# A change to a kernel

A Trainium2 kernel in Tile for eight cores. Each change is traced through the code before it is run; then its result is given, and at the end why.

## The inputs

From the reference program:

~~~python
D_MODEL = 1024
BATCH = 1
SEQ = 2048
DEPTH = 1
N_MEM = 256
MIX_WIDTH = D_MODEL
CONV_WIDTH = MIX_WIDTH // 2
CONV_GROUPS = 8
CONV_K = 3
GLA_HEADS = 4
GLA_DV = (MIX_WIDTH - CONV_WIDTH) // GLA_HEADS
GLA_DK = GLA_DV // 2
GLA_K_TOTAL = GLA_HEADS * GLA_DK
GLA_V_TOTAL = GLA_HEADS * GLA_DV
GLA_LOWRANK = 16
GLA_GATE_NORM = 16.0
GLA_CHUNK = 64
XA_HEADS = 4
XA_HEAD_DIM = D_MODEL // XA_HEADS
D_FF = 4 * D_MODEL
EPS = 1e-6
SPLITS = [CONV_WIDTH, CONV_WIDTH, CONV_WIDTH,
          GLA_K_TOTAL, GLA_K_TOTAL, GLA_V_TOTAL, GLA_V_TOTAL,
          GLA_LOWRANK, GLA_LOWRANK]
W_IN_COLS = int(sum(SPLITS))
kernel_name = "hybrid_conv_gla_memxattn_encoder_block"
_drawn_inputs = setup_float32
def setup_float32(seed: int = 0) -> dict:
    key = jax.random.key(0)
    ks = jax.random.split(key, 24)
    L, D = DEPTH, D_MODEL
    nrm = lambda k, shape, fan_in: jax.random.normal(k, shape, jnp.float32) * (fan_in ** -0.5)
    gain = lambda k, shape: 1.0 + 0.01 * jax.random.normal(k, shape, jnp.float32)
    bias = lambda k, shape: 0.1 * jax.random.normal(k, shape, jnp.float32)
    return {
        "x": jax.random.normal(ks[0], (BATCH, SEQ, D), jnp.float32),
        "mem": jax.random.normal(ks[1], (BATCH, N_MEM, D), jnp.float32),
        "mix_norm": gain(ks[2], (L, D)),
        "w_in": nrm(ks[3], (L, D, W_IN_COLS), D),
        "conv_w": nrm(ks[4], (L, CONV_K, CONV_WIDTH), CONV_K),
        "conv_norm": gain(ks[5], (L, CONV_WIDTH)),
        "w_af": nrm(ks[6], (L, GLA_LOWRANK, GLA_K_TOTAL), GLA_LOWRANK),
        "b_af": bias(ks[7], (L, GLA_K_TOTAL)),
        "w_ab": nrm(ks[8], (L, GLA_LOWRANK, GLA_K_TOTAL), GLA_LOWRANK),
        "b_ab": bias(ks[9], (L, GLA_K_TOTAL)),
        "gla_norm": gain(ks[10], (L, GLA_DV)),
        "w_out": nrm(ks[11], (L, MIX_WIDTH, D), MIX_WIDTH),
        "xa_norm": gain(ks[12], (L, D)),
        "mem_norm": gain(ks[13], (L, D)),
        "w_xq": nrm(ks[14], (L, D, D), D),
        "w_xkv": nrm(ks[15], (L, D, 2 * D), D),
        "w_xo": nrm(ks[16], (L, D, D), D),
        "mlp_norm": gain(ks[17], (L, D)),
        "w_up": nrm(ks[18], (L, D, D_FF), D),
        "w_down": nrm(ks[19], (L, D_FF, D), D_FF),
        "final_norm": gain(ks[20], (D,)),
    }
def setup_float32(seed=0):
    import zlib
    import numpy as np
    out = dict(_drawn_inputs(seed))
    spreads = {}
    factors = {'mix_norm': 4.293,
     'conv_norm': 8.0,
     'b_af': 5.133,
     'b_ab': 4.993,
     'gla_norm': 8.0,
     'xa_norm': 8.0,
     'mem_norm': 8.0,
     'mlp_norm': 7.247,
     'final_norm': 5.925}
    for name, (base, spread) in spreads.items():
        noise = np.random.default_rng([zlib.crc32(name.encode()), seed]).standard_normal(out[name].shape)
        drawn = base * np.exp(spread * noise) if base else spread * noise
        out[name] = __import__('jax').numpy.asarray(drawn.astype(out[name].dtype))
    for name, factor in factors.items():
        out[name] = (out[name] * factor).astype(out[name].dtype)
    return out
def setup_inputs():
    return {k: jnp.asarray(v).astype(jnp.bfloat16) for k, v in setup_float32(0).items()}
~~~

## The kernel

This version passes the check below. Parts that the changes do not touch are left out, as marked.

~~~python
import numpy as np
import concourse.bass as bass
import concourse.tile as tile
from concourse import mybir
from concourse.libnrt import PhysicalAddress, get_dma_mask_from_physical, logical_to_physical_core_id
BF = mybir.dt.bfloat16
F32 = mybir.dt.float32
FH = mybir.dt.float16
AF = mybir.ActivationFunctionType
OP = mybir.AluOpType
AX = mybir.AxisListType
ET = mybir.EngineType
EPS = 1e-6
NENG = 8
GROUPS = [list(range(8))]
def input_shard_spec():
    r = ("core_a", "core_b", "hbm")
    return {
        "x": (None, r, None),
        "w_xkv": (None, None, r),
        "w_xq": (None, r, None),
        "w_xo": (None, None, r),
    }
def bcast(ap, n):
    return ap.unsqueeze(len(ap.shape)).to_broadcast(list(ap.shape) + [n])
def kernel(tc, ins, outs):
    nc = tc.nc
    V, S, G, PE = nc.vector, nc.scalar, nc.gpsimd, nc.tensor
# ... lines 29 to 55 left out
    W = {k: ins[k][0].rearrange("(k p) n -> p k n", p=128)
         for k in ("w_in", "w_out", "w_xkv", "w_xo", "w_up", "w_down")}
    from contextlib import ExitStack
    with ExitStack() as es:
        cst = es.enter_context(tc.tile_pool(name="cst", bufs=1))
        wp = es.enter_context(tc.tile_pool(name="wp", bufs=6))
        big = es.enter_context(tc.tile_pool(name="big", bufs=1))
        wk = es.enter_context(tc.tile_pool(name="wk", bufs=2))
        ps = es.enter_context(tc.tile_pool(name="ps", bufs=8, space=bass.MemoryType.PSUM))
        es.enter_context(tc.manual_schedule(engines={ET.PE, ET.Activation, ET.DVE, ET.Pool, ET.SP}))
        def psum(shape, dt=F32, name="bank"):
            return ps.tile(shape, dt, tag="bank", name=name)
        xt = big.tile([128, 2, 1024], BF, tag="k4", bufs=8, name="xt")
        ck = cst.tile([128, 898], mybir.dt.uint16, name="ck")
        S.preload_act_table_set("natural_log_exp_and_others")
        idh = ck[:, 0:128].bitcast(FH)
        ident, ones, blk1 = (ck[:, i * 128:i * 128 + 128].bitcast(BF) for i in (1, 2, 3))
        maskt = ck[:, 512:640]
        cum = [ck[:, 640 + dd * 128:768 + dd * 128].bitcast(FH) for dd in range(2)]
        halves = ck[:, 896:898].bitcast(FH)
        for b in range(2):
            nc.sync.dma_start(out=xt[:, b, :], in_=x[b * 128:b * 128 + 128, :])
        nc.sync.dma_start(out=ck[:], in_=t_cst[:])
        prow = cst.tile([8, 128], BF, name="prow")
        prow2 = cst.tile([24, 128], BF, name="prow2")
        prow3 = cst.tile([25, 128], BF, name="prow3")
        def rows(ap1d):
            return ap1d.rearrange("(k p) -> k p", p=128)
        S.dma_start(out=prow[0:8, :], in_=rows(ins["mix_norm"][0]))
        wab = cst.tile([33, 512], BF, name="wab")
        V.memset(wab[:], 0.0)
        epst = cst.tile([128, 1], F32, name="epst")
        V.memset(epst[:], EPS)
        lnst = cst.tile([128, 1], F32, name="lnst")
        V.memset(lnst[:], -float(np.log(16.0)))
        S.dma_start(out=wab[0:16, 0:256], in_=ins["w_af"][0])
        S.dma_start(out=wab[16:32, 256:512], in_=ins["w_ab"][0])
        rallf = big.tile([128, 8, 264], F32, tag="k8a", name="rall")
        rall = rallf[:].bitcast(BF)
        kva = big.tile([128, 8, 512], FH, tag="k8b", name="kva")
        wqk = big.tile([128, 8, 1024], BF, tag="k16a", name="wqk")
        vwo = big.tile([128, 8, 8, 128], BF, name="vwo")
        halg = big.tile([128, 8, 16], FH, name="halg")
        ex = ExitStack()
        cc = ex.enter_context(tc.collective(replica_groups=GROUPS, shared_outs=[rallf[:], kva[:], halg[:], wqk[:], vwo[:]], sems=5))
        def share(dst, src, i):
            inc = cc.remote_dma_broadcast_einops(dst, src, remote_sem=cc.sems[i], repeat="R p f -> S p R f")
            cc.wait_inc(cc.sems[i], inc, acquire=[dst])
        off = 0
        G.dma_start(out=wab[32:33, 0:256], in_=ins["b_af"][0:1, :])
        G.dma_start(out=wab[32:33, 256:512], in_=ins["b_ab"][0:1, :])
        pmt = cst.tile([128, 48], F32, name="pmt")
        for nm, n in (("mem_norm", 8), ("conv_w", 12), ("conv_norm", 4), ("gla_norm", 1), ("xa_norm", 8), ("mlp_norm", 8), ("final_norm", 8)):
            src = ins[nm][0] if nm != "final_norm" else ins[nm][:]
            if nm == "conv_w":
                src = src.rearrange("j d -> (j d)")
            G.dma_start(out=prow2[off:off + n, :] if off < 24 else prow3[off - 24:off - 24 + n, :], in_=rows(src))
            off += n
            if nm == "conv_norm":
                G.dma_start(out=pmt[:], in_=t_pm[bass.ds(pid, 1), :, :].rearrange("a p f -> (a p) f"))
        def wchunk(key, k0, k1, c0, c1, eng=nc.sync):
            n = (k1 - k0) * (c1 - c0)
            t = wp.tile([128, n], BF, tag="w", name="w_" + key)
            v = t[:].rearrange("p (k n) -> p k n", k=k1 - k0)
            eng.dma_start(out=v, in_=W[key][:, k0:k1, c0:c1])
            return v
        wlr = cst.tile([128, 8, 32], BF, name="wlr")
        nc.sync.dma_start(out=wlr[:], in_=W["w_in"][:, :, 3072:3104])
        w_qk = wchunk("w_in", 0, 8, 1536, 2048)
        memt = big.tile([128, 2, 1024], BF, tag="k4", bufs=8, name="memt")
        nc.sync.dma_start(out=memt[:], in_=mem.rearrange("(b p) d -> p b d", p=128))
        w_v = wchunk("w_in", 0, 8, 2048, 2560)
        wkv = cst.tile([128, 8, 256], BF, name="wkv")
        wqs = big.tile([128, 1024], BF, name="wqs")
        wos = big.tile([128, 8, 128], BF, name="wos")
        cfk = cst.tile([128, 32], F32, name="cfk")
        V.memset(cfk[:], 1.0)
        V.memset(cfk[:, 0:32:8], 0.0)
        warm = cst.tile([128, 512], BF, name="warm")
        V.memset(warm[:], 0.0)
        pw = psum([128, 512])
        def warm_up(n):
            for i in range(n):
                PE.matmul(pw[:], lhsT=warm[:, 0:128], rhs=warm[:], start=True, stop=True)
        warm_up(9)
        gf = cst.tile([128, 64], F32, name="gf")
        g_mix, g_mem, g_conv, g_gla = gf[:, 0:8], gf[:, 12:20], gf[:, 32:36], gf[:, 36:37]
        g_xa, g_mlp, g_fin = gf[:, 37:45], gf[:, 45:53], gf[:, 53:61]
        def sumsq(xap, n, width, on_act):
            junk = wk.tile([128, 1024], BF, tag="w2k", name="junk", bufs=6)
            ss = wk.tile([128, 1], F32, tag="ss", name="ss", bufs=4)
            if on_act:
                S.activation(junk[:n, :width], xap, AF.Square, accum_out=ss[:n])
            else:
                V.scalar_tensor_tensor(junk[:n, :width], xap, 1.0, xap, OP.mult, OP.mult, accum_out=ss[:n])
            return ss
        def rstd(ss, n, width):
            S.activation(ss[:n], ss[:n], AF.Ln, scale=1.0 / width, bias=epst[:n])
            S.activation(ss[:n], ss[:n], AF.Exp, scale=-0.5)
        def trans_T(xs):
            pa_, pb_ = psum([128, 5, 128], FH), psum([128, 3, 128], FH)
            for k in range(8):
                PE.transpose(pa_[:, k, :] if k < 5 else pb_[:, k - 5, :], xs[:, k * 128:k * 128 + 128], idh)
            return pa_, pb_
        def evac_T(p, dst, g, n=5):
            V.tensor_tensor(dst[:, 0:n, :], p[0][:], bcast(g[:, 0:n], 128), OP.mult)
            for k in range(n, 8):
                S.activation(dst[:, k, :], p[1][:, k - n, :], AF.Copy, scale=g[:, k:k + 1])
        hT = big.tile([128, 8, 258], FH, tag="k4", bufs=8, name="hT")
        ss0 = sumsq(xt[:, 0, :], 128, 1024, True)
        ss1 = sumsq(xt[:, 1, :], 128, 1024, False)
        p_g = psum([128, 8], BF)
        PE.transpose(p_g[:], prow[:], ident[0:8, 0:8])
        p_gm = p_g
        payf = big.tile([128, 264], F32, name="pay")
        lr = big.tile([33, 256], BF, name="lr")
        V.memset(lr[32:33, :], 1.0)
        V.memset(payf[:, 260:264], 0.0)
        warm_up(2)
        rstd(ss0, 128, 1024)
        rstd(ss1, 128, 1024)
        xs_, px = [], []
        for b, ss in ((0, ss0), (1, ss1)):
            xs = wk.tile([128, 128], FH, tag="w1k", name="xs", bufs=8)
            V.tensor_scalar(xs[:], idh, ss[:], None, OP.mult)
            px.append([psum([128, n, 128]) for n in ((4, 4) if b == 0 else (4, 2, 2))])
            for k in range(8):
                PE.matmul(px[b][k // 4][:, k % 4, :] if b == 0 or k < 6 else px[b][2][:, k - 6, :], lhsT=xt[:, b, k * 128:k * 128 + 128],
                          rhs=xs[:], start=True, stop=True)
        warm_up(5)
        V.tensor_copy(gf[:, 0:8], p_gm[:])
        evac_T(px[0], hT[:, :, 1:129], g_mix, 4)
        V.tensor_tensor(hT[:, 0:4, 129:257], px[1][0][:], bcast(g_mix[:, 0:4], 128), OP.mult)
        V.tensor_tensor(hT[:, 4:6, 129:257], px[1][1][:], bcast(g_mix[:, 4:6], 128), OP.mult)
        for k in (6, 7):
            S.activation(hT[:, k, 129:257], px[1][2][:, k - 6, :], AF.Copy, scale=g_mix[:, k:k + 1])
        hal = big.tile([128, 8, 2], FH, name="hal")
        G.tensor_copy(hal[:], hT[:, :, 1:257:255])
        share(halg[:], hal[:].rearrange("p k s -> p (k s)"), 2)
        def proj(p_ap, w, c0, n, rhs, nk=8):
            for k in range(nk):
                PE.matmul(p_ap, lhsT=w[:, k, c0:c0 + n], rhs=rhs(k), start=(k == 0), stop=(k == nk - 1))
        own = lambda k: hT[:, k, 1:257]
        full = lambda k: hT[:, k, :]
        plr = psum([32, 256])
        proj(plr[:], wlr, 0, 32, own)
        S.copy(lr[0:32, :], plr[:])
        S.dma_start(out=wkv[:], in_=W["w_xkv"])
        w_cu = wchunk("w_in", 0, 8, 1024, 1536, S)
# ... lines 205 to 210 left out
        for b in range(2):
            PE.matmul(pz[b][:], lhsT=lr[:, b * 128:b * 128 + 128], rhs=wab[:], start=True, stop=True)
        gw = wp.tile([128, 4, 512], F32, tag="w", name="gw")
        la, mn = gw[:, 0:2, :], gw[:, 2:4, :]
        lah = big.tile([128, 2, 512], FH, tag="u2", name="lah")
        proj(pk[:, 1, :], w_qk, 384, 128, own)
        mss = [None, None]
        V.tensor_scalar(mn[:, 1, :], pz[1][:], 0.0, None, OP.min)
        S.activation(la[:, 0, :], pz[0][:], AF.Abs)
        V.tensor_scalar(mn[:, 0, :], pz[0][:], 0.0, None, OP.min)
        S.activation(la[:, 1, :], pz[1][:], AF.Abs)
        S.activation(la[:, 0, :], la[:, 0, :], AF.Exp, scale=-1.0)
        S.activation(la[:, 1, :], la[:, 1, :], AF.Exp, scale=-1.0)
        mss[0] = sumsq(memt[:, 0, :], 128, 1024, False)
        S.activation(la[:, 0, :], la[:, 0, :], AF.Ln, bias=1.0)
        S.activation(la[:, 1, :], la[:, 1, :], AF.Ln, bias=1.0)
        for b in range(2):
            V.tensor_tensor(lah[:, b, :], mn[:, b, :], la[:, b, :], OP.subtract)
        mss[1] = sumsq(memt[:, 1, :], 128, 1024, False)
        kT = big.tile([128, 2, 256], FH, name="kT")
        qT = big.tile([128, 2, 256], FH, name="qT")
        S.copy(kT[:], pk[:])
        pq = psum([128, 2, 256])
        for t in range(2):
            proj(pq[:, t, :], w_qk, t * 128, 128, own)
        vt = big.tile([128, 2, 512], FH, name="vt")
        pv_ = [psum([128, 512]) for b in range(2)]
        def vproj(b, k0, k1):
            for k in range(k0, k1):
                PE.matmul(pv_[b][:], lhsT=hT[:, k, 1 + b * 128:129 + b * 128], rhs=w_v[:, k, :], start=(k == 0), stop=(k == 7))
# ... lines 241 to 243 left out
        for dd in range(2):
            for t in range(2):
                for b in range(2):
                    fs = slice(dd * 256 + t * 128, dd * 256 + t * 128 + 128)
                    PE.matmul(ppc[dd][:, t * 2 + b, :], lhsT=lah[:, b, fs], rhs=cum[dd], start=True, stop=True)
                    PE.matmul(phs[:, dd * 4 + t * 2 + b, :], lhsT=lah[:, b, fs], rhs=halves, start=True, stop=True)
        ek = big.tile([128, 4, 256], F32, tag="k4", bufs=8, name="ek")
        eq = big.tile([128, 4, 256], F32, tag="k4", bufs=8, name="eq")
        kd = big.tile([128, 4, 256], BF, name="kd")
        qd = big.tile([128, 4, 256], BF, name="qd")
        kd8 = kd[:].rearrange("p i (b t) -> p (i b) t", b=2)
        a12 = cst.tile([128, 8, 2], F32, name="a12")
        a1, a2 = a12[:, :, 0], a12[:, :, 1]
        dcy = cst.tile([128, 8], F32, name="dcy")
        hs_ = cst.tile([128, 8, 2], F32, name="hs_")
        def edir(dst, dd, sign):
            S.activation(dst[:, dd * 2:dd * 2 + 2, :].rearrange("p a b -> p (a b)"), ppc[dd][:].rearrange("p a b -> p (a b)"),
                         AF.Exp, scale=s16 * sign * (1 - 2 * dd))
        for dd in range(2):
            edir(ek, dd, -1)
            V.tensor_tensor(kd[:, dd * 2:dd * 2 + 2, :], kT[:], ek[:, dd * 2:dd * 2 + 2, :], OP.mult)
        S.copy(hs_[:], phs[:])
        S.activation(a12[:], hs_[:], AF.Exp, scale=s16)
        rstd(mss[0], 128, 1024)
        rstd(mss[1], 128, 1024)
        mxs = []
        for b in range(2):
            xs = wk.tile([128, 1024], FH, tag="w2k", name="xs", bufs=6)
            V.tensor_scalar(xs[:], memt[:, b, :], mss[b][:], None, OP.mult)
            mxs.append(xs)
        V.tensor_tensor(dcy[:], a1, a2, OP.mult)
        vproj(0, 4, 8)
        vproj(1, 0, 8)
        kdt = big.tile([128, 8, 128], BF, tag="v2", name="kdt")
        pkt = [psum([128, 4, 128], BF) for dd in range(2)]
        for i in range(8):
            PE.transpose(pkt[i // 4][:, i % 4, :], kd8[:, i, :], ident)
        S.copy(vt[:, 0, :], pv_[0][:])
        S.copy(kdt[:, 4:8, :], pkt[1][:])
        S.copy(vt[:, 1, :], pv_[1][:])
        V.tensor_copy(kdt[:, 0:4, :], pkt[0][:])
        mT = big.tile([128, 8, 256], FH, tag="k4", bufs=8, name="mT")
        p_g = psum([128, 24], BF)
        PE.transpose(p_g[:], prow2[:], ident[0:24, 0:24])
        pm_ = [trans_T(mxs[0])]
        V.tensor_copy(gf[:, 12:36], p_g[:])
        S.activation(qT[:], pq[:], AF.Copy, scale=0.125)
        evac_T(pm_[0], mT[:, :, 0:128], g_mem)
        for dd in range(2):
            edir(eq, dd, 1)
        U = big.tile([128, 8, 128], F32, tag="k4", bufs=8, name="U")
# ... lines 295 to 314 left out
        hsel = big.tile([128, 2, 8, 8], F32, name="hsel")
# ... lines 316 to 324 left out
        G.dma_start(out=wqs[:], in_=ins["w_xq"][0])
        G.dma_start(out=wos[:], in_=W["w_xo"])
        pm_.append(trans_T(mxs[1]))
        evac_T(pm_[1], mT[:, :, 128:256], g_mem)
        yT = big.tile([128, 8, 256], FH, tag="k4", bufs=8, name="yT")
        conv_yc = [None, None]
        def conv_mm(t, fill=()):
            fill = iter(fill)
            def step(n=2):
                for _, f in zip(range(n), fill):
                    f()
            pcu = psum([128, 258])
            proj(pcu[:], w_cu, t * 128, 128, full)
            cu = wk.tile([128, 258], FH, tag="w1k", name="cu", bufs=8)
# ... lines 339 to 341 left out
            hp = wk.tile([128, 258], F32, tag="w1k", name="hp", bufs=8)
            V.tensor_tensor(hp[:], pcc[:], cu[:], OP.mult)
            step()
            acc = wk.tile([128, 256], F32, tag="w1k", name="acc", bufs=8)
# ... lines 346 to 353 left out
            if t % 2 == 0:
                conv_yc[t // 2] = wk.tile([128, 2, 256], F32, tag="w2k", name="yc", bufs=6)
            V.tensor_tensor(conv_yc[t // 2][:, t % 2, :], pcb[:], acc[:], OP.mult)
        csq = [None, None]
        def conv_sq(h):
            yc = conv_yc[h]
            sq = wk.tile([128, 2, 256], BF, tag="w1k", name="sq", bufs=8)
            S.activation(sq[:], yc[:], AF.Square)
            csq[h] = sq
        def conv_norm(h):
            yc, sq = conv_yc[h], csq[h]
            pss = psum([128, 512])
            PE.matmul(pss[:], lhsT=blk1, rhs=sq[:].rearrange("p a b -> p (a b)"), start=True, stop=True)
            l = wk.tile([128, 2, 256], F32, tag="w2k", name="rl", bufs=6)
            lf = l[:].rearrange("p a b -> p (a b)")
            S.activation(lf, pss[:], AF.Ln, scale=1.0 / 64, bias=epst[:])
            S.activation(lf, lf, AF.Exp, scale=-0.5)
            for t2 in range(2):
                t = h * 2 + t2
                V.scalar_tensor_tensor(yT[:, t, :], yc[:, t2, :], g_conv[:, t:t + 1], l[:, t2, :], OP.mult, OP.mult)
        def mem_kv():
            kv = big.tile([128, 512], FH, name="kv")
            pkm = psum([128, 2, 256])
            for t in range(2):
                proj(pkm[:, t, :], wkv, t * 128, 128, lambda k: mT[:, k, :])
            S.copy(kv[:], pkm[:].rearrange("p t m -> p (t m)"))
            share(kva[:], kv[:], 1)
        kT_ = lambda j: kva[:, j // 2, (j % 2) * 256:(j % 2) * 256 + 256]
        vT_ = lambda j, mt: kva[:, 4 + j // 2, (j % 2) * 256 + mt * 128:(j % 2) * 256 + mt * 128 + 128]
        wqT = big.tile([128, 8, 128], BF, name="wqT")
        def wq_T():
            p = psum([128, 8, 128], BF)
            for k in range(8):
                PE.transpose(p[:, k, :], wqs[:, k * 128:k * 128 + 128], ident)
            S.copy(wqT[:], p[:])
        def fold_qk():
            o = big.tile([128, 1024], BF, tag="u2", name="wqko")
            for hp in range(2):
                p = psum([128, 2, 256])
                for e in range(2):
                    for kk in range(2):
                        j = (hp * 2 + e) * 2 + kk
                        PE.matmul(p[:, e, :], lhsT=wqT[:, j, :], rhs=kT_(j), start=(kk == 0), stop=(kk == 1))
                S.copy(o[:, hp * 512:hp * 512 + 512], p[:].rearrange("p a b -> p (a b)"))
            share(wqk[:], o[:], 3)
        pvo = []
        def fold_vo():
            for hp in range(2):
                p = psum([128, 4, 128])
                for i in range(4):
                    h, mt = hp * 2 + i // 2, i % 2
                    for kk in range(2):
                        PE.matmul(p[:, i, :], lhsT=vT_(h * 2 + kk, mt), rhs=wos[:, h * 2 + kk, :], start=(kk == 0), stop=(kk == 1))
                pvo.append(p)
        def share_vo():
            o = big.tile([128, 8, 128], BF, tag="v2", name="vwoo")
            for hp in range(2):
                V.tensor_copy(o[:, hp * 4:hp * 4 + 4, :], pvo[hp][:])
            share(vwo[:].rearrange("p r t n -> p r (t n)"), o[:].rearrange("p t n -> p (t n)"), 4)
        sg = big.tile([128, 4, 256], FH, name="sg")
        def gate(h):
            pg = psum([128, 2, 256])
            for t2 in range(2):
                proj(pg[:, t2, :], w_g, (h * 2 + t2) * 128, 128, own)
            e_ = wk.tile([128, 2, 256], F32, tag="w2k", name="eg", bufs=6)
            S.activation(e_[:], pg[:], AF.Exp, scale=-1.0)
            S.activation(e_[:], e_[:], AF.Ln, bias=1.0)
            S.activation(e_[:], e_[:], AF.Exp, scale=-1.0)
            V.scalar_tensor_tensor(sg[:, h * 2:h * 2 + 2, :], pg[:], g_gla, e_[:], OP.mult, OP.mult)
        po = [None, None]
        def intra(e):
# ... lines 425 to 431 left out
            at = wk.tile([128, 2, 2, 128], FH, tag="w1k", name="at", bufs=8)
# ... lines 433 to 436 left out
        def intra_o(e, ats):
            po[e] = psum([128, 2, 2, 128], name=f"po{e}")
            for b in range(2):
                for t in range(2):
                    h = t * 2 + e
                    first = b == 0 and t == 0
                    PE.matmul(po[e][:, t, b, :], lhsT=vt[:, b, h * 128:h * 128 + 128], rhs=ats[:, b, t, :],
                              start=first, stop=False, skip_group_check=not first)
        Sst = big.tile([128, 4, 128], F32, name="Sst")
        Sb = big.tile([128, 8, 128], BF, name="Sb")
        wgt = cst.tile([128, 32], F32, name="wgt")
        def weights():
            lall = cst.tile([128, 32], F32, name="lall")
            incl = cst.tile([128, 32], F32, name="incl")
# ... lines 451 to 454 left out
            V.tensor_tensor(lall3, ld.rearrange("p j i -> p i j"), pm3, OP.mult)
            V.tensor_tensor_scan(incl[:], cfk[:], lall[:], 0.0, OP.mult, OP.add)
            V.tensor_tensor(lall3[:, 0:2, :], incl3[:, 0:2, 7:8].to_broadcast([128, 2, 8]), incl3[:, 0:2, :], OP.subtract)
            V.tensor_tensor(lall3[:, 2:4, :], incl3[:, 2:4, :], lall3[:, 2:4, :], OP.subtract)
            S.activation(wgt[:], lall[:], AF.Exp, scale=s16)
            V.tensor_tensor(wgt[:], wgt[:], pmt[:, 0:32], OP.mult)
        def diags(i):
            def one(n, j):
                (V if i < 2 else G).tensor_scalar(dgw[:, i * 7 + n, :], idh, wgt[:, i * 8 + j:i * 8 + j + 1], None, OP.mult)
            return [lambda n=n, j=j: one(n, j) for n, j in enumerate(range(0, 7) if i < 2 else range(1, 8))]
        pS = []
        def combine():
            for dd in range(2):
                p = psum([128, 2, 128])
                pS.append(p)
                for t in range(2):
                    i = dd * 2 + t
                    for n, j in enumerate(range(0, 7) if i < 2 else range(1, 8)):
                        PE.matmul(p[:, t, :], lhsT=dgw[:, i * 7 + n, :], rhs=rall[:, j, i * 128:i * 128 + 128],
                                  start=(n == 0), stop=(n == 6))
        def states(dd):
            ssc = a1 if dd == 0 else a2
            for t in range(2):
                i = dd * 2 + t
                n0 = i * 2 if dd == 0 else i * 2 + 1
                V.scalar_tensor_tensor(Sst[:, i, :], pS[dd][:, t, :], dcy[:, n0:n0 + 1], U[:, n0, :], OP.mult, OP.add)
            for t in range(2):
                i = dd * 2 + t
                n0, n1 = (i * 2, i * 2 + 1) if dd == 0 else (i * 2 + 1, i * 2)
                S.activation(Sb[:, n0, :], pS[dd][:, t, :], AF.Copy, scale=ssc[:, n0:n0 + 1])
                V.tensor_scalar(Sb[:, n1, :], Sst[:, i, :], ssc[:, n1:n1 + 1], None, OP.mult)
        def inter(e):
            sl = slice(e * 64, e * 64 + 64)
            for b in range(2):
                for t in range(2):
                    for dd in range(2):
                        PE.matmul(po[e][:, t, b, :], lhsT=Sb[sl, dd * 4 + t * 2 + b, :],
                                  rhs=qd[sl, dd * 2 + t, b * 128:b * 128 + 128], start=False, stop=(dd == 1),
                                  skip_group_check=not (b == 0 and t == 0))
        def gla_sq(e):
            sq = wk.tile([128, 512], BF, tag="w1k", name="sq", bufs=8)
            S.activation(sq[:], po[e][:].rearrange("p t b c -> p (t b c)"), AF.Square)
            return sq
        def gla_out(e, sq):
            pof = po[e][:].rearrange("p t b c -> p (t b c)")
            pss = psum([128, 512])
            PE.matmul(pss[:], lhsT=ones, rhs=sq[:], start=True, stop=True)
            l = wk.tile([128, 512], F32, tag="w2k", name="rl", bufs=6)
            S.activation(l[:], pss[:], AF.Ln, scale=1.0 / 128, bias=epst[:])
            S.activation(l[:], l[:], AF.Exp, scale=-0.5)
            on = wk.tile([128, 2, 256], FH, tag="w1k", name="on", bufs=8)
            V.tensor_tensor(on[:].rearrange("p a b -> p (a b)"), pof, l[:], OP.mult)
            V.tensor_tensor(yT[:, 4 + e:8:2, :], on[:], sg[:, e:4:2, :], OP.mult)
# ... lines 508 to 511 left out
        dgt = big.tile([128, 28, 128], FH, tag="k16b", name="dgt")
        dgw = dgt[:]
        w_o.append(wchunk("w_out", 4, 8, 0, 1024))
        w_up = [wchunk("w_up", 0, 8, 512 * i, 512 * i + 512) for i in range(6)]
        conv_mm(1)
# ... lines 517 to 522 left out
        p_g = psum([128, 26], BF)
        PE.transpose(p_g[:, 0:25], prow3[:], ident[0:25, 0:25])
        V.tensor_copy(gf[:, 36:61], p_g[:, 0:25])
        conv_norm(0)
# ... lines 527 to 532 left out
        conv_norm(1)
        combine()
        fold_vo()
        states(0)
        states(1)
        share_vo()
        gate(1)
        intra_o(0, at0)
        intra_o(1, at1)
        x1 = big.tile([128, 8, 256], F32, tag="k16b", name="x1")
        h2 = big.tile([128, 8, 256], BF, tag="k4", bufs=8, name="h2")
        sq1 = big.tile([128, 8, 256], BF, tag="k4", bufs=8, name="sq1")
        pwo = {}
        def wout_part(b, h, ks, first=False, last=False):
            bs = slice(b * 128, b * 128 + 128)
            if first:
                pwo[b, h] = psum([128, 4, 128], name=f"pwo{b}{h}")
            p = pwo[b, h]
            for m in range(4):
                mm = h * 4 + m
                if first:
                    PE.matmul(p[:, m, :], lhsT=xt[:, b, mm * 128:mm * 128 + 128], rhs=ident, start=(m == 0), stop=False,
                              skip_group_check=m > 0)
                for k in ks:
                    PE.matmul(p[:, m, :], lhsT=w_o[k // 4][:, k % 4, mm * 128:mm * 128 + 128], rhs=yT[:, k, bs],
                              start=False, stop=last and k == ks[-1], skip_group_check=m > 0)
        inter(0)
        sq_a = gla_sq(0)
        inter(1)
        sq_b = gla_sq(1)
        wout_part(0, 0, range(4), first=True)
        gla_out(0, sq_a)
        wout_part(0, 1, range(4), first=True)
        gla_out(1, sq_b)
        wout_part(1, 0, range(4), first=True)
        wout_part(1, 1, range(4), first=True)
        for b in range(2):
            for h in range(2):
                wout_part(b, h, (4, 6))
        for b in range(2):
            bs = slice(b * 128, b * 128 + 128)
            for h in range(2):
                wout_part(b, h, (5, 7), last=True)
                p = pwo[b, h]
                hs = slice(h * 4, h * 4 + 4)
                V.tensor_tensor(h2[:, hs, bs], p[:], bcast(g_xa[:, hs], 128), OP.mult)
                S.activation(sq1[:, hs, bs], p[:], AF.Square)
                S.copy(x1[:, hs, bs], p[:])
        x2 = [big.tile([128, 4, 256], F32, tag="k4", bufs=8, name=f"x2{h}") for h in range(2)]
        h3 = big.tile([128, 8, 256], BF, tag="k4", bufs=8, name="h3")
        sq2 = big.tile([128, 8, 256], BF, tag="k4", bufs=8, name="sq2")
        rq, pr, mx, sm, psc, ppt, prT = {}, {}, {}, {}, {}, {}, {}
        half = lambda b: slice(b * 128, b * 128 + 128)
        def stat(b):
            pst = psum([128, 2])
            for k in range(8):
                PE.matmul(pst[:, 0:1], lhsT=sq1[:, k, half(b)], rhs=ones[:, 0:1], start=(k == 0), stop=(k == 7))
            rq[b] = wk.tile([128, 2], F32, tag="rq", name="rq")
            S.activation(rq[b][:, 1:2], pst[:, 0:1], AF.Ln, scale=1.0 / 1024, bias=epst[:])
            S.activation(rq[b][:, 0:1], rq[b][:, 1:2], AF.Exp, scale=-0.5, bias=lnst[:])
            V.tensor_scalar(rq[b][:, 1:2], rq[b][:, 0:1], -1.0, None, OP.mult)
        def scores(b, h2_, k0=0, k1=8):
            if h2_ == 0 and k0 == 0:
                pr[b] = wk.tile([128, 4, 256], BF, tag="w2k", name="pr", bufs=6)
                mx[b] = wk.tile([128, 4], F32, tag="mx", name="mx")
                sm[b] = wk.tile([128, 4], F32, tag="sm", name="sm")
            if k0 == 0:
                psc[b, h2_] = psum([128, 2, 256])
            p = psc[b, h2_][:].rearrange("p a b -> p (a b)")
            for k in range(k0, k1):
                PE.matmul(p, lhsT=h2[:, k, half(b)], rhs=wqk[:, k, h2_ * 512:h2_ * 512 + 512], start=(k == 0), stop=(k == 7))
        def softmax(b, h2_):
            p = psc[b, h2_]
            hs = slice(h2_ * 2, h2_ * 2 + 2)
            V.tensor_reduce(mx[b][:, hs], p[:], AX.X, OP.max)
            V.tensor_scalar(mx[b][:, hs], mx[b][:, hs], rq[b][:, 1:2], None, OP.mult)
            for e in range(2):
                h = h2_ * 2 + e
                S.activation(pr[b][:, h, :], p[:, e, :], AF.Exp, bias=mx[b][:, h:h + 1], scale=rq[b][:, 0:1], accum_out=sm[b][:, h:h + 1])
        def softnorm(b):
            V.reciprocal(sm[b][:], sm[b][:])
            for h in range(4):
                V.tensor_scalar(pr[b][:, h, :], pr[b][:, h, :], sm[b][:, h:h + 1], None, OP.mult)
        def pT(b):
            ppt = [psum([128, 4, 128], BF) for i in range(2)]
            prT[b] = wk.tile([128, 8, 128], BF, tag="w2k", name="prT", bufs=6)
            for h in range(4):
                for mt in range(2):
                    PE.transpose(ppt[h // 2][:, (h % 2) * 2 + mt, :], pr[b][:, h, mt * 128:mt * 128 + 128], ident)
            for i in range(2):
                V.tensor_copy(prT[b][:, i * 4:i * 4 + 4, :], ppt[i][:])
        pxo = {}
        def xo(b, h, m0=0, m1=4):
            if m0 == 0:
                pxo[b, h] = psum([128, 4, 128], name="pxo")
            p = pxo[b, h]
            for m in range(m0, m1):
                for k in range(8):
                    PE.matmul(p[:, m, :], lhsT=vwo[:, h * 4 + m, k, :], rhs=prT[b][:, k, :], start=(k == 0), stop=(k == 7))
        def xo_add(b, h):
            hs, bs = slice(h * 4, h * 4 + 4), half(b)
            V.tensor_tensor(x2[h][:, :, bs], pxo[b, h][:], x1[:, hs, bs], OP.add)
        def xo_out(b, h):
            hs, bs = slice(h * 4, h * 4 + 4), half(b)
            V.tensor_tensor(h3[:, hs, bs], x2[h][:, :, bs], bcast(g_mlp[:, hs], 128), OP.mult)
            S.activation(sq2[:, hs, bs], x2[h][:, :, bs], AF.Square)
        actt = [big.tile([128, 16, 256], BF, tag="k8" + "ab"[i], name=f"act{i}") for i in range(2)]
        def relu2(p, dst):
            ru = wk.tile([128, 512], BF, tag="w1k", name="ru", bufs=8)
            S.activation(ru[:], p[:].rearrange("p a b -> p (a b)"), AF.Relu)
            r3 = ru[:].rearrange("p (a b) -> p a b", a=p.shape[1])
            V.tensor_tensor(dst, r3, r3, OP.mult)
        upp = {}
        def up_half(c, b, m0, m1):
            if m0 == 0:
                upp[c, b] = psum([128, 4, 128], name="upp")
            p = upp[c, b]
            for m in range(m0, m1):
                proj(p[:, m, :], w_up[c], m * 128, 128, lambda k: h3[:, k, half(b)])
            if m1 == 4:
                relu2(p, actt[0][:, c * 4:c * 4 + 4, half(b)])
        scores(0, 0)
        stat(0)
# ... lines 656 to 683 left out
        wd67 = big.tile([128, 8, 1024], BF, tag="vwo", name="wd67")
        for i in range(2):
            nc.sync.dma_start(out=wd67[:, i * 4:i * 4 + 4, :], in_=W["w_down"][:, 24 + i * 4:28 + i * 4, :])
        w_d5 = [big.tile([128, 2, 1024], BF, tag="k4", bufs=8, name=f"wd5{i}") for i in range(4)]
        for i in range(4):
            nc.sync.dma_start(out=w_d5[i][:], in_=W["w_down"][:, 16 + i * 2:18 + i * 2, :])
        w_up += [wchunk("w_up", 0, 8, 512 * i, 512 * i + 512) for i in range(6, 8)]
        for i in range(4):
            t = wchunk("w_down", 4 * i, 4 * i + 4, 0, 1024)
            w_dn += [t[:, k, :] for k in range(4)]
        w_dn += [w_d5[k // 2][:, k % 2, :] for k in range(8)] + [wd67[:, k, :] for k in range(8)]
        up_half(1, 0, 0, 4)
        up_half(0, 1, 0, 4)
        up_half(1, 1, 0, 4)
        for c in range(2, 8):
            for mp in range(2):
                p = psum([128, 2, 256])
                for m in range(2):
                    proj(p[:, m, :], w_up[c], (mp * 2 + m) * 128, 128, lambda k: h3[:, k, :])
                j = c * 4 + mp * 2
                relu2(p, actt[j // 16][:, j % 16:j % 16 + 2, :])
            if c == 2:
                pst = psum([128, 256])
                for k in range(8):
                    PE.matmul(pst[:], lhsT=ones, rhs=sq2[:, k, :], start=(k == 0), stop=(k == 7))
                r2b = big.tile([128, 256], F32, name="r2b")
                V.tensor_scalar(r2b[:], pst[:], 1.0 / 1024, EPS, OP.mult, OP.add)
                V.reciprocal(r2b[:], r2b[:])
        ex.close()
        gat = [big.tile([128, 8, 1024], BF, tag="k16" + "ab"[b], name=f"gat{b}") for b in range(2)]
        ov = out[0].rearrange("(r b p) d -> b p r d", r=8, b=2)
        cc = es.enter_context(tc.collective(replica_groups=GROUPS, shared_outs=[gat[0][:], gat[1][:]], sems=5))
        def gather(b, rows, parts):
            for arm in tc.SwitchCoreId([ET.Pool, ET.SP], n=512):
                me = arm.logical % 8
                dst = logical_to_physical_core_id(arm.logical % 128 - me, arm.node_id_4, trn_type="TRN2")
                pa = PhysicalAddress.from_phys(dst)
                if me == 0 and b == 0:
                    cc.wait_entry_barrier(synchronizes=[gat[0][:], gat[1][:]])
                free = get_dma_mask_from_physical(arm.pa.phys, dst)
                eng = [e for e in range(16) if free >> e & 1][:NENG]
                for c0, c1, sem in parts:
                    if me:
                        cc.remote_dma(gat[b][rows, me, c0:c1], gat[b][rows, 0, c0:c1], remote_sem=cc.sems[sem], pid=pa.pnc,
                                      routing_id=pa.rid, dma_engine_mask=sum(1 << e for e in eng))
                    else:
                        cc.wait_inc(cc.sems[sem], 7 * NENG, acquire=[gat[b][rows, 1:8, c0:c1]])
                        nc.sync.dma_start(out=ov[b][rows, :, c0:c1], in_=gat[b][rows, :, c0:c1])
        class Group:
            def __init__(self, t0, n, b, r0):
                self.n, self.b, self.tok, self.rows = n, b, slice(t0, t0 + n), slice(r0, r0 + n)
                self.yg = wk.tile([128, 8, 128], BF, tag="w2k", name="yg", bufs=6)
                self.sq = wk.tile([128, 8, 128], BF, tag="w2k", name="ysq", bufs=6)
                self.pt, self.pst = None, None
            def product(self, m0, m1):
                n, tok = self.n, self.tok
                p = psum([128, m1 - m0, n])
                for m in range(m0, m1):
                    for k in range(32):
                        PE.matmul(p[:, m - m0, :], lhsT=w_dn[k][:, m * 128:m * 128 + 128],
                                  rhs=actt[k // 16][:, k % 16, tok], start=(k == 0), stop=(k == 31))
                yt = wk.tile([128, 4, 128], F32, tag="w2k", name="y", bufs=6)
                y = yt[:, 0:m1 - m0, 0:n]
                V.tensor_tensor(y, p[:], r2b[:, tok].unsqueeze(1).to_broadcast([128, m1 - m0, n]), OP.mult)
                V.tensor_tensor(y, y, x2[m0 // 4][:, m0 % 4:m0 % 4 + m1 - m0, tok], OP.add)
                S.activation(self.sq[:, m0:m1, 0:n], y, AF.Square)
                V.tensor_tensor(self.yg[:, m0:m1, 0:n], y, bcast(g_fin[:, m0:m1], n), OP.mult)
            def turn(self, m0, m1):
                if m0 == 0:
                    self.pt = [psum([128, 4, 128], BF) for i in range(2)]
                    self.pst = psum([128, 2])
                for m in range(m0, m1):
                    PE.transpose(self.pt[m // 4][self.rows, m % 4, :], self.yg[:, m, 0:self.n], ident)
                for m in range(m0, m1):
                    PE.matmul(self.pst[self.rows, 0:1], lhsT=self.sq[:, m, 0:self.n], rhs=ones[:, 0:1], start=(m == 0), stop=(m == 7))
            def store(self, parts):
                r, b = self.rows, self.b
                rf = wk.tile([128, 1], F32, tag="rf", name="rf")
                S.activation(rf[r], self.pst[r, 0:1], AF.Ln, scale=1.0 / 1024, bias=epst[r])
                S.activation(rf[r], rf[r], AF.Exp, scale=-0.5)
                S.activation(gat[b][r, 0, 0:512], self.pt[0][r].rearrange("p a b -> p (a b)"), AF.Copy, scale=rf[r])
                V.tensor_scalar(gat[b][r, 0, 512:1024], self.pt[1][r].rearrange("p a b -> p (a b)"), rf[r], None, OP.mult)
                gather(b, r, parts)
        ga, gb, gc = Group(0, 128, 0, 0), Group(128, 64, 1, 0), Group(192, 64, 1, 64)
        ga.product(0, 4)
        ga.product(4, 8)
        gb.product(0, 4)
        ga.turn(0, 8)
        ga.store([(0, 1024, 0)])
        gb.product(4, 8)
        gc.product(0, 4)
        gb.turn(0, 8)
        gb.store([(0, 1024, 1)])
        gc.product(4, 7)
        gc.turn(0, 4)
        gc.product(7, 8)
        gc.turn(4, 7)
        gc.turn(7, 8)
        gc.store([(0, 512, 2), (512, 1024, 3)])
~~~

## The check

Each version is built for the chip and then run in the instruction-level simulator with its race detector on. The run must end, and the outputs must be finite and agree with the reference within bounds. A version can fail by a data race, a semaphore race, a deadlock, NaN or inf, wrong values, a read of memory that it has not written, or a refusal by the build. The simulator fills memory that was never written with NaN and refuses most reads of bytes that still belong to an earlier tile. Tile gives a tile its slot at its first write; tiles of one tag take their slots in the order in which the code first writes them, while other ready work may be reordered; a deadlock over slots is found when the kernel is built. The race detector takes semaphore waits and drains, with what follows from them, as order. Queue order serves between TensorE's matmuls and transposes, except in the row-tile case below; on another engine it does not order a compute instruction's write after an earlier compute instruction's read, whatever the distance. It also counts as data races, when nothing orders them, two engines on one PSUM bank and 32-partition quadrant, reads included; two matmuls from different row tiles of one tiling mode into one bank and quadrant; and two Pool instructions in which different Q7 cores both read or both write the same 16 partitions, the cores being counted from each operand's start partition. A wait on an engine's compute instruction covers its earlier compute instructions. Most reads of SBUF or PSUM bytes last written under another tensor's name are refused, padding included.

## Change 1, to the kernel above

~~~diff
--- before.py
+++ after.py
@@ -168,12 +168,16 @@
         PE.transpose(p_g[:], prow[:], ident[0:8, 0:8])
         p_gm = p_g
         payf = big.tile([128, 264], F32, name="pay")
-        lr = big.tile([33, 256], BF, name="lr")
+        lr = big.tile([33, 256], BF, tag="lr", name="lr")
         V.memset(lr[32:33, :], 1.0)
         V.memset(payf[:, 260:264], 0.0)
-        warm_up(2)
         rstd(ss0, 128, 1024)
         rstd(ss1, 128, 1024)
+        pxr = []
+        for b in range(2):
+            pxr.append(psum([128, 8, 128], BF))
+            for k in range(8):
+                PE.transpose(pxr[b][:, k, :], xt[:, b, k * 128:k * 128 + 128], ident)
         xs_, px = [], []
         for b, ss in ((0, ss0), (1, ss1)):
             xs = wk.tile([128, 128], FH, tag="w1k", name="xs", bufs=8)
@@ -189,6 +193,9 @@
         V.tensor_tensor(hT[:, 4:6, 129:257], px[1][1][:], bcast(g_mix[:, 4:6], 128), OP.mult)
         for k in (6, 7):
             S.activation(hT[:, k, 129:257], px[1][2][:, k - 6, :], AF.Copy, scale=g_mix[:, k:k + 1])
+        xT = big.tile([128, 8, 256], BF, tag="xT", name="xT")
+        for b in range(2):
+            V.tensor_copy(xT[:, :, b * 128:b * 128 + 128], pxr[b][:])
         hal = big.tile([128, 8, 2], FH, name="hal")
         G.tensor_copy(hal[:], hT[:, :, 1:257:255])
         share(halg[:], hal[:].rearrange("p k s -> p (k s)"), 2)
@@ -550,12 +557,9 @@
             p = pwo[b, h]
             for m in range(4):
                 mm = h * 4 + m
-                if first:
-                    PE.matmul(p[:, m, :], lhsT=xt[:, b, mm * 128:mm * 128 + 128], rhs=ident, start=(m == 0), stop=False,
-                              skip_group_check=m > 0)
                 for k in ks:
                     PE.matmul(p[:, m, :], lhsT=w_o[k // 4][:, k % 4, mm * 128:mm * 128 + 128], rhs=yT[:, k, bs],
-                              start=False, stop=last and k == ks[-1], skip_group_check=m > 0)
+                              start=first and m == 0 and k == ks[0], stop=last and k == ks[-1], skip_group_check=m > 0)
         inter(0)
         sq_a = gla_sq(0)
         inter(1)
@@ -575,9 +579,9 @@
                 wout_part(b, h, (5, 7), last=True)
                 p = pwo[b, h]
                 hs = slice(h * 4, h * 4 + 4)
-                V.tensor_tensor(h2[:, hs, bs], p[:], bcast(g_xa[:, hs], 128), OP.mult)
-                S.activation(sq1[:, hs, bs], p[:], AF.Square)
-                S.copy(x1[:, hs, bs], p[:])
+                V.tensor_tensor(x1[:, hs, bs], p[:], xT[:, hs, bs], OP.add)
+                V.tensor_tensor(h2[:, hs, bs], x1[:, hs, bs], bcast(g_xa[:, hs], 128), OP.mult)
+                S.activation(sq1[:, hs, bs], x1[:, hs, bs], AF.Square)
         x2 = [big.tile([128, 4, 256], F32, tag="k4", bufs=8, name=f"x2{h}") for h in range(2)]
         h3 = big.tile([128, 8, 256], BF, tag="k4", bufs=8, name="h3")
         sq2 = big.tile([128, 8, 256], BF, tag="k4", bufs=8, name="sq2")
@@ -636,7 +640,9 @@
             hs, bs = slice(h * 4, h * 4 + 4), half(b)
             V.tensor_tensor(h3[:, hs, bs], x2[h][:, :, bs], bcast(g_mlp[:, hs], 128), OP.mult)
             S.activation(sq2[:, hs, bs], x2[h][:, :, bs], AF.Square)
-        actt = [big.tile([128, 16, 256], BF, tag="k8" + "ab"[i], name=f"act{i}") for i in range(2)]
+        actt = [big.tile([128, 16 - i * 4, 256], BF, tag="k8" + "ab"[i], name=f"act{i}") for i in range(2)]
+        actt.append(big.tile([128, 4, 256], BF, tag="v2", name="act2"))
+        act = lambda k: (actt[0], k) if k < 16 else (actt[1], k - 16) if k < 28 else (actt[2], k - 28)
         def relu2(p, dst):
             ru = wk.tile([128, 512], BF, tag="w1k", name="ru", bufs=8)
             S.activation(ru[:], p[:].rearrange("p a b -> p (a b)"), AF.Relu)
@@ -695,24 +701,33 @@
         up_half(1, 0, 0, 4)
         up_half(0, 1, 0, 4)
         up_half(1, 1, 0, 4)
+        def sqsum():
+            t = [big.tile([128, 4, 256], F32, tag="k4", bufs=8, name="sqs0"), big.tile([128, 2, 256], F32, tag="u2", name="sqs1"),
+                 big.tile([128, 256], BF, tag="lr", name="sqs2")]
+            G.tensor_tensor(t[0][:], sq2[:, 0:4, :], sq2[:, 4:8, :], OP.add)
+            G.tensor_tensor(t[1][:], t[0][:, 0:2, :], t[0][:, 2:4, :], OP.add)
+            G.tensor_tensor(t[2][:], t[1][:, 0, :], t[1][:, 1, :], OP.add)
+            return t[2][:]
         for c in range(2, 8):
             for mp in range(2):
                 p = psum([128, 2, 256])
                 for m in range(2):
                     proj(p[:, m, :], w_up[c], (mp * 2 + m) * 128, 128, lambda k: h3[:, k, :])
                 j = c * 4 + mp * 2
-                relu2(p, actt[j // 16][:, j % 16:j % 16 + 2, :])
+                t, j = act(j)
+                relu2(p, t[:, j:j + 2, :])
             if c == 2:
+                sqs = sqsum()
+            if c == 5:
                 pst = psum([128, 256])
-                for k in range(8):
-                    PE.matmul(pst[:], lhsT=ones, rhs=sq2[:, k, :], start=(k == 0), stop=(k == 7))
+                PE.matmul(pst[:], lhsT=ones, rhs=sqs, start=True, stop=True)
                 r2b = big.tile([128, 256], F32, name="r2b")
                 V.tensor_scalar(r2b[:], pst[:], 1.0 / 1024, EPS, OP.mult, OP.add)
                 V.reciprocal(r2b[:], r2b[:])
         ex.close()
         gat = [big.tile([128, 8, 1024], BF, tag="k16" + "ab"[b], name=f"gat{b}") for b in range(2)]
         ov = out[0].rearrange("(r b p) d -> b p r d", r=8, b=2)
-        cc = es.enter_context(tc.collective(replica_groups=GROUPS, shared_outs=[gat[0][:], gat[1][:]], sems=5))
+        cc = es.enter_context(tc.collective(replica_groups=GROUPS, shared_outs=[gat[0][:], gat[1][:]], sems=6))
         def gather(b, rows, parts):
             for arm in tc.SwitchCoreId([ET.Pool, ET.SP], n=512):
                 me = arm.logical % 8
@@ -734,14 +749,14 @@
                 self.n, self.b, self.tok, self.rows = n, b, slice(t0, t0 + n), slice(r0, r0 + n)
                 self.yg = wk.tile([128, 8, 128], BF, tag="w2k", name="yg", bufs=6)
                 self.sq = wk.tile([128, 8, 128], BF, tag="w2k", name="ysq", bufs=6)
-                self.pt, self.pst = None, None
+                self.pt, self.pst, self.npt = None, None, 4 if t0 == 192 else 2
             def product(self, m0, m1):
                 n, tok = self.n, self.tok
                 p = psum([128, m1 - m0, n])
                 for m in range(m0, m1):
                     for k in range(32):
                         PE.matmul(p[:, m - m0, :], lhsT=w_dn[k][:, m * 128:m * 128 + 128],
-                                  rhs=actt[k // 16][:, k % 16, tok], start=(k == 0), stop=(k == 31))
+                                  rhs=act(k)[0][:, act(k)[1], tok], start=(k == 0), stop=(k == 31))
                 yt = wk.tile([128, 4, 128], F32, tag="w2k", name="y", bufs=6)
                 y = yt[:, 0:m1 - m0, 0:n]
                 V.tensor_tensor(y, p[:], r2b[:, tok].unsqueeze(1).to_broadcast([128, m1 - m0, n]), OP.mult)
@@ -750,10 +765,11 @@
                 V.tensor_tensor(self.yg[:, m0:m1, 0:n], y, bcast(g_fin[:, m0:m1], n), OP.mult)
             def turn(self, m0, m1):
                 if m0 == 0:
-                    self.pt = [psum([128, 4, 128], BF) for i in range(2)]
+                    self.pt = [psum([128, 8 // self.npt, 128], BF) for i in range(self.npt)]
                     self.pst = psum([128, 2])
                 for m in range(m0, m1):
-                    PE.transpose(self.pt[m // 4][self.rows, m % 4, :], self.yg[:, m, 0:self.n], ident)
+                    q = 8 // self.npt
+                    PE.transpose(self.pt[m // q][self.rows, m % q, :], self.yg[:, m, 0:self.n], ident)
                 for m in range(m0, m1):
                     PE.matmul(self.pst[self.rows, 0:1], lhsT=self.sq[:, m, 0:self.n], rhs=ones[:, 0:1], start=(m == 0), stop=(m == 7))
             def store(self, parts):
@@ -761,8 +777,13 @@
                 rf = wk.tile([128, 1], F32, tag="rf", name="rf")
                 S.activation(rf[r], self.pst[r, 0:1], AF.Ln, scale=1.0 / 1024, bias=epst[r])
                 S.activation(rf[r], rf[r], AF.Exp, scale=-0.5)
-                S.activation(gat[b][r, 0, 0:512], self.pt[0][r].rearrange("p a b -> p (a b)"), AF.Copy, scale=rf[r])
-                V.tensor_scalar(gat[b][r, 0, 512:1024], self.pt[1][r].rearrange("p a b -> p (a b)"), rf[r], None, OP.mult)
+                w = 1024 // self.npt
+                for i in range(self.npt):
+                    o, p = gat[b][r, 0, i * w:i * w + w], self.pt[i][r].rearrange("p a b -> p (a b)")
+                    if i % 2:
+                        S.activation(o, p, AF.Copy, scale=rf[r])
+                    else:
+                        V.tensor_scalar(o, p, rf[r], None, OP.mult)
                 gather(b, r, parts)
         ga, gb, gc = Group(0, 128, 0, 0), Group(128, 64, 1, 0), Group(192, 64, 1, 64)
         ga.product(0, 4)
@@ -779,4 +800,4 @@
         gc.product(7, 8)
         gc.turn(4, 7)
         gc.turn(7, 8)
-        gc.store([(0, 512, 2), (512, 1024, 3)])
+        gc.store([(i * 256, i * 256 + 256, 2 + i) for i in range(4)])
~~~

### Trace

1. The diff, hunk by hunk.
 - `lr` gets its own tag "lr", 512 bytes per partition.
 - `warm_up(2)` goes. Two BF banks `pxr[b]` take eight transposes each from `xt`.
 - `xT` (tag "xT", 4096 bytes per partition) is copied from `pxr` by V.
 - `wout_part` loses the identity matmul on `xt`. Its `start` moves to the first weight matmul of each bank.
 - The evacuation of `pwo` adds `xT` into `x1`. `h2` and `sq1` are then made from `x1`.
 - `actt` becomes 16 + 12 + 4 rows, the last four in tag "v2". `act(k)` indexes them.
 - `sqsum` makes `sqs0` (tag "k4"), `sqs1` (tag "u2") and `sqs2` (tag "lr") on Pool. It is called at c == 2. The `pst` matmul moves to c == 5.
 - The second collective has `sems=6`.
 - `Group` gets `npt`, 4 for the group at token 192. `store` evacuates by `npt` pieces, and the last store sends four parts.

2. PSUM at the start. In code order the banks are `pw`, `p_g`, `pxr[0]`, `pxr[1]`, two for `px[0]` and three for `px[1]`. That is nine against `bufs=8`. Can the ninth, `px[1][2]`, get a slot? `pw` is held, since `warm_up(5)` follows on PE. `p_g` is freed by `V.tensor_copy(gf[:, 0:8], p_gm[:])`. V has only the two `xs` scalings before that copy, and they need `rstd` and no later matmul. So V reaches the copy and the slot comes free. After that `evac_T` frees `px[0]`, and the two `xT` copies free `pxr`. No cycle here.

3. `pxr` shape: 8 × 128 × 2 = 2048 bytes, one bank. Each transpose writes 128 two-byte elements at unit step from an even start, so by the Trainium skill's account of 2-byte transposes every pair is an aligned word. V then reads BF from PSUM and writes SBUF, which is legal. The values are exact copies of `xt`.

4. `wout_part`. With `first=True`, `ks = range(4)`, and m = 0, k = 0 has `start=True`. It clears the bank's bits on all four quadrants and overwrites its 128 columns. m = 1, k = 0 has `start=False` and finds its bits clear, so it overwrites; k = 1 to 3 add. The later calls `(4, 6)` and `(5, 7)` have `first` False and add. The residual comes back through `xT[:, hs, bs]`, whose columns b*128 on match `pxr[b]`. `x1` is F32 in tag "k16b" and is written before `h2` and `sq1` read it. Only V reads `p` now, and the sum is right.

5. `act(k)`. Up chunk c = 0 goes to `actt[0][:, 0:4]`. At c = 4, j = 16 maps to `actt[1]` row 0. At c = 6, mp = 1, j = 26 maps to rows 10 and 11. At c = 7, j = 28 and 30 map to `actt[2]` rows 0 and 2. No pair straddles a boundary. The product's k runs over the same map. "v2" takes 4 × 256 × 2 = 2048 bytes, the size of `kdt` and `vwoo`, both dead by then. This holds.

6. Slots of "k4", where `bufs=8`. A new tile, `sqs0`, joins at c == 2. Which tiles hold slots then? First writes in code order are `xt`, `memt`, `hT`, `ek`, `eq`, `mT`, `U`, `yT`, `h2`, `sq1`, `x2[0]`, `h3`, `sq2`, `x2[1]`, `wd50` to `wd53`, and now `sqs0`. The lifetimes of the last eight before `sqs0` are:
 - `x2[0]` and `x2[1]` are read by `product` in `V.tensor_tensor(y, y, x2[m0 // 4]...)`, at the end.
 - `w_d5[0..3]` are loaded before the c loop and read by `product` through `w_dn`, rows 16 to 23.
 - `h3` is read by `proj(p[:, m, :], w_up[c], ..., lambda k: h3[:, k, :])` for every c up to 7.
 - `sq2` is read by `G.tensor_tensor(t[0][:], sq2[:, 0:4, :], sq2[:, 4:8, :], OP.add)`, the very instruction that first writes `sqs0`.

 That is 2 + 4 + 1 + 1 = 8, so every slot is held even with all older tiles released.

7. Who can release one for `sqs0`? Not `sq2`, since its last reader is the instruction that waits for the slot. Not `x2` or `w_d5`, since `product` scales by `r2b`, which comes from `pst`, which comes from `sqs`. Only `h3` is left, and its release needs the projections of c = 6 and c = 7.

8. Do those projections come before the matmul that needs `sqs`? At c == 5, `PE.matmul(pst[:], lhsT=ones, rhs=sqs, ...)` is written, and c = 6 and 7 follow it. PE is in `manual_schedule`, so its queue keeps this order. Could reordering still rescue it? `pst` and the later `p` are both of tag "bank", and tiles of one tag are first written in code order, so c = 6's first write cannot pass `pst`. The cycle is `sqs0` slot → release of `h3` → c = 6, 7 matmuls → `pst` → `sqs2` → `sqs0`.

9. Would the earlier code have met this? There, `pst` read `sq2` directly and no ninth "k4" tile existed. Eight tiles fitted eight slots. The early release of `xt` does not help, because `xt` is not among the eight. The left-out lines between `stat(0)` and `wd67` cannot end the lives of `x2`, `h3`, `sq2` or `w_d5`, whose later readers are all printed.

10. The remaining places, briefly.
 - The Pool adds read and write SBUF over the same partitions on each core. F32 and BF are ordinary there.
 - `sqs1` is 2 × 256 × 4 = 2048 bytes, as are the other "u2" tiles. `sqs2` is 512 bytes, as is `lr`.
 - Semaphores 2 + i run to 5, and `sems=6` covers them.
 - With `npt` = 4, q = 2 and w = 256: m = 7 lands in `pt[3]` slot 1, and the four pieces cover 0 to 1024. Each piece sits in its own bank, so ACT and V do not share one.
 - SBUF grows by about 4 KiB for `xT`. The total cannot be formed, since tiles may be declared in left-out lines.

11. Weighing. The cycle over the "k4" slots is certain in any order the rules permit, and it is found while the kernel is built, before any simulated value exists. A refusal for space by `xT` is only possible and cannot be summed. The forecast is a deadlock: `sqs0` never gets a slot while `h3` waits for matmuls behind `pst`.

Verdict before the run: it deadlocks (chance of passing: 4 in 100).

### Result

The version deadlocked.

~~~text
concourse.bass_interp.DeadlockException: Deadlock detected!
Tile sqs0_1568 (needed by I-1571, InstTensorTensor from kernel.py::707) is waiting for a slot of tag 'k4' of pool 'big' (bufs=8); all of that tag's slots are held by h3_1092, sq2_1093, wd50_1400, wd51_1401, wd52_1402, wd53_1403, x20_1090, x21_1091.
If the tiles on a line above must be live at the same time, raise bufs= for their tag or give some of them another tag.
Core 0, ins I-1572, InstTensorTensor from kernel.py::708 deadlocked waiting for instruction I-1571, InstTensorTensor from kernel.py::707 to complete in instruction I-1572
Core 0, ins I-1573, InstTensorTensor from kernel.py::709 deadlocked waiting for instruction I-1572, InstTensorTensor from kernel.py::708 to complete in instruction I-1573
Core 0, ins I-1695, InstMatmult from kernel.py::723 deadlocked waiting for instruction I-1573, InstTensorTensor from kernel.py::709 to complete in instruction I-1695
Core 0, ins I-1697, InstTensorScalarPtr from kernel.py::725 deadlocked waiting for instruction I-1695, InstMatmult from kernel.py::723 to complete in instruction I-1697
Core 0, ins I-1698, InstReciprocal from kernel.py::726 deadlocked waiting for instruction I-1697, InstTensorScalarPtr from kernel.py::725 to complete in instruction I-1698
Core 0, ins I-1700, InstMatmult from kernel.py::204 deadlocked waiting for instruction I-1695, InstMatmult from kernel.py::723 to start in instruction I-1700
Core 0, ins I-1701, InstMatmult from kernel.py::204 deadlocked waiting for instruction I-1695, InstMatmult from kernel.py::723 to start in instruction I-1701
Core 0, ins I-1701, InstMatmult from kernel.py::204 deadlocked waiting for instruction I-1700, InstMatmult from kernel.py::204 to start in instruction I-1701
Core 0, ins I-1702, InstMatmult from kernel.py::204 deadlocked waitin
~~~

## Trying a fix

Steps 6 to 8 found this fault: `sqs0_1568` lacks a "k4" slot while h3, sq2, x20, x21 and wd50 to wd53 hold all eight. The repair tried here gives `sqs0` another tag and needs 4096 bytes there. Tag "xT" has exactly that, and `xT` is last read before `sq2` is written.

~~~diff
--- before.py
+++ after.py
@@ -703,5 +703,5 @@
         up_half(1, 1, 0, 4)
         def sqsum():
-            t = [big.tile([128, 4, 256], F32, tag="k4", bufs=8, name="sqs0"), big.tile([128, 2, 256], F32, tag="u2", name="sqs1"),
+            t = [big.tile([128, 4, 256], F32, tag="xT", name="sqs0"), big.tile([128, 2, 256], F32, tag="u2", name="sqs1"),
                  big.tile([128, 256], BF, tag="lr", name="sqs2")]
             G.tensor_tensor(t[0][:], sq2[:, 0:4, :], sq2[:, 4:8, :], OP.add)
~~~

`sqs0` now waits only for the `x1` additions that read `xT`, and these precede `sq2` by data, so no cycle remains. Both tiles take 4 × 256 × 4 = 8 × 256 × 2 = 4096 bytes, so the patch adds no space. The printed tiles already sum to nearly 208 KiB with `xT`, and left-out tiles may exceed it. That hidden space fault is the main risk; the values and the other reused tags look sound. Chance of passing: 74 in 100.

The patched version passed the check.

The run confirms that the build now orders the program and finds space for it, and that values hold in the simulator; the patched version was not run on a chip. The patch cures the fault and keeps every part of the change. It adds no real order, since the first add reads `sq2`, which descends from every `x1` addition. Raising `bufs` of "k4" to nine would also break the cycle, at 8 × 258 × 2 = 4128 bytes more. By a count of the printed tiles with `xT`, 212608 bytes are already taken of about 208 KiB, so a ninth slot would not fit.

## Why change 1 failed

A slot goes to a tile at its first write, as the check states; the message shows that it stays held while a reader has yet to run. A slot whose last reader stands in PE order behind a result of the waiting tile can therefore never come free for it. Before the change `pst` read `sq2` directly, so eight "k4" tiles sufficed and nothing waited for a ninth.

On a chip. The build stops while the instructions are being ordered, so no program exists and nothing reaches a chip.

The trace in hindsight. The forecast was right, and by the real cause. Step 6 decided it by its count of holders, and steps 7 and 8 closed the ring.

Step 6, "`ek`, `eq`, `mT`": by first write it is `ek`, `mT`, `eq`, since `evac_T(pm_[0], ...)` precedes the `edir(eq, dd, 1)` calls. The last eight are unaffected.

Step 7, "since `product` scales by `r2b`": for `w_d5` the reader is a matmul that does not use `r2b`; PE order behind `pst` holds it. The reason is true for `x2`.

Step 2, "only the two `xs` scalings": `V.memset` of `lr` and `payf` also precede the copy; neither waits for a bank.

The doubt about space for `xT` was left open; the patched version keeps `xT` and passed.

To carry over. When a change adds a tile to a tag whose slots are full, list the last reader of every holder, and check that at least one holder's readers can all finish without waiting, through data, a slot or queue order, on the new tile's first write.
